# A change to a kernel

A Trainium2 kernel in Tile for eight cores. Each change is traced through the code before it is run; then its result is given, and at the end why.

## The inputs

From the reference program:

~~~python
D_MODEL = 2048
BATCH = 1
SEQ = 256
DEPTH = 1
ATT_HEAD_DIM = 64
ATT_Q_HEADS = 16
ATT_KV_HEADS = 4
ATT_GROUP = ATT_Q_HEADS // ATT_KV_HEADS
WINDOW = 128
ATT_BLOCK = WINDOW
ATT_WIDTH = ATT_Q_HEADS * ATT_HEAD_DIM
KV_WIDTH = ATT_KV_HEADS * ATT_HEAD_DIM
POOL_WINDOWS = (2, 4, 8, 16)
POOL_GROUPS = len(POOL_WINDOWS)
POOL_WIDTH = D_MODEL // 2
POOL_GROUP_DIM = POOL_WIDTH // POOL_GROUPS
D_INNER = D_MODEL
SSM_HEAD_DIM = 64
SSM_HEADS = D_INNER // SSM_HEAD_DIM
SSM_GROUPS = 4
HEADS_PER_GROUP = SSM_HEADS // SSM_GROUPS
D_STATE = 128
CONV_K = 4
CHUNK = 128
CONV_CH = D_INNER + 2 * SSM_GROUPS * D_STATE
N_BRANCH = 3
D_FF = -(-8 * D_MODEL // (3 * 256)) * 256
EPS = 1e-6
IN_WIDTHS = (ATT_WIDTH, KV_WIDTH, KV_WIDTH, POOL_WIDTH, D_INNER, CONV_CH, SSM_HEADS, N_BRANCH * D_MODEL)
IN_COLS = sum(IN_WIDTHS)
kernel_name = 'hybrid_gated_swa_pool_ssd_block'
_drawn_inputs = setup_float32
def setup_float32(seed: int = 0) -> dict:
    key = jax.random.key(0)
    ks = jax.random.split(key, 24)
    f32 = jnp.float32
    def nrm(k, shape, scale):
        return jax.random.normal(k, shape, f32) * scale
    dt0 = jnp.exp(jax.random.uniform(ks[6], (DEPTH, SSM_HEADS), f32, np.log(1e-3), np.log(1e-1)))
    dt_bias = dt0 + jnp.log(-jnp.expm1(-dt0))
    a_log = jnp.log(jax.random.uniform(ks[7], (DEPTH, SSM_HEADS), f32, 1.0, 16.0))
    return {
        'x': nrm(ks[0], (BATCH, SEQ, D_MODEL), 1.0),
        'ln1_w': 1.0 + nrm(ks[1], (DEPTH, D_MODEL), 0.05),
        'w_in': nrm(ks[2], (DEPTH, D_MODEL, IN_COLS), D_MODEL ** -0.5),
        'attn_sink': nrm(ks[3], (DEPTH, ATT_Q_HEADS), 0.5),
        'conv_w': nrm(ks[4], (DEPTH, CONV_K, CONV_CH), CONV_K ** -0.5),
        'conv_b': nrm(ks[5], (DEPTH, CONV_CH), 0.02),
        'dt_bias': dt_bias,
        'a_log': a_log,
        'd_skip': 1.0 + nrm(ks[8], (DEPTH, SSM_HEADS), 0.1),
        'ssm_norm_w': 1.0 + nrm(ks[9], (DEPTH, D_INNER), 0.05),
        'pool_w': nrm(ks[10], (DEPTH, POOL_GROUPS, POOL_GROUP_DIM, POOL_GROUP_DIM), POOL_GROUP_DIM ** -0.5),
        'pool_scale': 1.0 + nrm(ks[11], (DEPTH, POOL_WIDTH), 0.1),
        'w_attn_br': nrm(ks[12], (DEPTH, ATT_WIDTH, D_MODEL), ATT_WIDTH ** -0.5),
        'w_pool_br': nrm(ks[13], (DEPTH, POOL_WIDTH, D_MODEL), POOL_WIDTH ** -0.5),
        'w_ssm_br': nrm(ks[14], (DEPTH, D_INNER, D_MODEL), D_INNER ** -0.5),
        'w_out': nrm(ks[15], (DEPTH, D_MODEL, D_MODEL), D_MODEL ** -0.5),
        'ln2_w': 1.0 + nrm(ks[16], (DEPTH, D_MODEL), 0.05),
        'w_gate_up': nrm(ks[17], (DEPTH, D_MODEL, 2 * D_FF), D_MODEL ** -0.5),
        'w_down': nrm(ks[18], (DEPTH, D_FF, D_MODEL), D_FF ** -0.5),
        'final_w': 1.0 + nrm(ks[19], (D_MODEL,), 0.05),
    }
def setup_float32(seed=0):
    import zlib
    import numpy as np
    out = dict(_drawn_inputs(seed))
    spreads = {}
    factors = {'attn_sink': 8.0, 'conv_b': 4.188}
    for name, (base, spread) in spreads.items():
        noise = np.random.default_rng([zlib.crc32(name.encode()), seed]).standard_normal(out[name].shape)
        drawn = base * np.exp(spread * noise) if base else spread * noise
        out[name] = __import__('jax').numpy.asarray(drawn.astype(out[name].dtype))
    for name, factor in factors.items():
        out[name] = (out[name] * factor).astype(out[name].dtype)
    return out
def setup_inputs():
    return {k: jnp.asarray(v).astype(jnp.bfloat16) for k, v in setup_float32(0).items()}
~~~

## The kernel

This version passes the check below. Parts that the changes do not touch are left out, as marked.

~~~python
import numpy as np
import ml_dtypes
from concourse import mybir
import concourse.bass as bass
from concourse.replica_groups import PhysicalAddress, get_dma_mask_from_physical, logical_to_physical_core_id
ALL = ("core_a", "core_b", "hbm")
P = 128
BF = mybir.dt.bfloat16
F32 = mybir.dt.float32
ACTF = mybir.ActivationFunctionType
OP = mybir.AluOpType
EPS = 1e-6
NEG = -1e30
def input_shard_spec():
    return {
        "w_attn_br": (None, None, ALL),
        "w_pool_br": (None, None, ALL),
        "w_ssm_br": (None, None, ALL),
        "w_out": (None, None, ALL),
        "w_down": (None, None, ALL),
        "ln2_w": (None, ALL),
        "ssm_norm_w": (None, ALL),
# ... lines 23 to 31 left out
    ident = (i == j).astype(np.float32)
    tri = (i <= j).astype(np.float32)
# ... lines 34 to 42 left out
def kernel(tc, ins, outs):
    nc = tc.nc
    T = nc.tensor
    V = nc.vector
    A = nc.scalar
    G = nc.gpsimd
    S = nc.sync
# ... lines 50 to 53 left out
    pid = nc.sync.partition_id()
    pidg = nc.gpsimd.partition_id()
    pidv = nc.vector.partition_id()
    ds = bass.ds
# ... lines 58 to 63 left out
    ):
        def ps(shape=(P, 512), dt=F32, tag="ps"):
            return pp.tile(list(shape), dt, name=tag, tag=tag, bufs=5 if tag == "ps" else 3)
        def wtile(name, cols, tag=None, k=16):
            return wp.tile([P, k, cols], BF, name=name, tag=tag or name)
        cst = cp.tile([P, 8 * P], BF, name="cst")
        ident = cst[:, 0:128]
        tri = cst[:, 128:256]
        lst = cst[:, 256:384]
        mask_s = cst[:, 384:512]
        amask = cst[:, 512:896]
        ones = cst[:, 896:1024]
        A.dma_start(out=cst[:, 0:256], in_=ctab[:, :])
        vr1 = cp.tile([16, P], BF, name="vr1")
        G.dma_start(out=vr1[:], in_=ins["ln1_w"][0].rearrange("(k p) -> k p", p=P))
        sqd = cp.tile([P, 2], F32, name="sqd")
        V.memset(sqd[:, 0:1], 1.0)
        V.memset(ones, 1.0)
        epsc = cp.tile([P, 1], F32, name="epsc")
        V.memset(epsc[:], EPS)
        eps4 = cp.tile([P, 1], F32, name="eps4")
        V.memset(eps4[:], 4 * EPS)
        A.activation(sqd[:, 1:2], sqd[:, 0:1], ACTF.Sqrt)
        zw = cp.tile([P, 256], BF, name="zw", tag="fw")
        V.memset(zw[:], 0.0)
        pairv = pidv // 2
        zs = cp.tile([P, 2], BF, name="zs")
        V.tensor_copy(zs[:], zw[:, ds(pairv * 2, 2)])
        pwm = ps((P, 256), tag="pj")
        def warm(n):
            for i in range(n):
                T.matmul(pwm[:], ones, zw[:], start=True, stop=True)
        warm(11)
        x_sb = kp.tile([P, 2, 2048], BF, name="x_sb", tag="big", bufs=1)
# ... lines 98 to 100 left out
        par = pid % 2
        def load(dst, src, pieces):
            n = src.shape[1] // pieces
            for i in range(pieces):
                S.dma_start(out=dst[:, i * n:(i + 1) * n, :], in_=src[:, i * n:(i + 1) * n, :])
        def load_x(c):
            S.dma_start(out=x_sb[:, :, c * 512:(c + 1) * 512], in_=xr_[:, :, c * 512:(c + 1) * 512])
        w_xs = wtile("w_xs", 256, "s0")
        def load_xs(c):
            S.dma_start(out=w_xs[:, 4 * c:4 * c + 4, :], in_=win[:, 4 * c:4 * c + 4, ds(pid * 256 + 4608, 256)])
# ... lines 111 to 124 left out
        def load_g(br):
            load(w_g[br], win[:, :, ds(pid * 256 + (7712 + br * 2048), 256)], 4)
# ... lines 127 to 132 left out
        w_q = wtile("w_q", 128)
        load(w_q, win[:, :, ds(pid * 128, 128)], 4)
        load_g(2)
        pw = cp.tile([P, 2, 128], BF, name="pw")
        S.dma_start(out=pw[:], in_=ins["pool_w"][0][ds(pair, 1), :, ds(par * 128, 128)].rearrange("o (h p) d -> p (o h) d", p=P))
        hj = cp.tile([P, 8], BF, name="hj")
        holds = {}
        for nm in ("w_pb", "w_s1"):
            holds[nm] = wtile("hold_" + nm, 256, nm, 8)
            G.memset(holds[nm][:, 0, 0:1], 0.0)
        wgu_ = ins["w_gate_up"][0].rearrange("(k p) c -> p k c", p=P)
        nhalf = cp.tile([P, 8], F32, name="nhalf")
        G.memset(nhalf[:], -0.5)
        vra = cp.tile([15, P], BF, name="vra")
        vrb = cp.tile([5, P], BF, name="vrb")
# ... lines 148 to 151 left out
        for jj in range(2):
            G.dma_start(out=vra[4 * jj:4 * jj + 4, :], in_=cw[:, ds(pidg * 256 + 128 * jj, 128)])
        G.dma_start(out=vra[12:14, :], in_=cb_[0, ds(pidg * 256, 256)].rearrange("(j p) -> j p", p=P))
        G.dma_start(out=vra[8:12, :], in_=cw[:, ds(bcg_off, 128)])
        G.dma_start(out=vra[14:15, :], in_=cb_[:, ds(bcg_off, 128)])
        smalls = cp.tile([P, 14], BF, name="smalls")
        G.dma_start(out=smalls[:, 0:4], in_=ins["dt_bias"][0].partition_broadcast(P))
        G.dma_start(out=smalls[:, 4:8], in_=ins["a_log"][0].partition_broadcast(P))
        G.dma_start(out=smalls[:, 8:12], in_=ins["d_skip"][0].partition_broadcast(P))
        G.dma_start(out=smalls[:, 12:14], in_=ins["attn_sink"][0].partition_broadcast(P))
        G.dma_start(out=vrb[0:2, :], in_=ins["ssm_norm_w"][0].rearrange("(j p) -> j p", p=P))
        G.dma_start(out=vrb[2:4, :], in_=ins["ln2_w"][0].rearrange("(j p) -> j p", p=P))
        G.dma_start(out=vrb[4:5, :], in_=ins["pool_scale"][:, ds(pidg * 128, 128)])
        band = cp.tile([P, 384], BF, name="band")
        G.dma_start(out=band[:], in_=btab[ds(pairg, 1), :, :].rearrange("o p c -> (o p) c"))
        xr = kp.tile([P, 3, 260], BF, name="xr")
        G.memset(xr[:, :, 0:3], 0.0)
        pwd = cp.tile([P, 1], F32, name="pwd")
        G.tensor_tensor(pwd[:], nhalf[:, 1:2], nhalf[:, 0:1], OP.pow)
        G.tensor_scalar(lst, tri, -1.0, 1.0, OP.mult, OP.add)
        G.tensor_scalar(mask_s, lst, NEG, None, OP.mult)
        G.tensor_tensor(cst[:, 640:768], tri, ident, OP.subtract)
        G.tensor_scalar(cst[:, 512:640], cst[:, 640:768], NEG, None, OP.mult)
        G.tensor_scalar(cst[:, 640:768], cst[:, 640:768], -NEG, NEG, OP.mult, OP.add)
        G.tensor_copy(cst[:, 768:896], cst[:, 512:640])
        def gbuf(name, shape, dt=BF):
            return cp.tile(shape, dt, name=name, tag=name)
        hT = cp.tile([P, 16, 256], BF, name="hT", tag="hT")
        BC = gbuf("BC", [P, 2, 256])
        ap_g = gbuf("ap_g", [P, 2, 8, 256])
        attg = ap_g[:, 0]
        ppl = gbuf("ppl", [P, 2, 256])
        kvx = gbuf("kvx", [P, 2, 128])
        ymg = ap_g[:, 1]
        ssmg = gbuf("ssmg", [P, 8, 512])
        mrgg = gbuf("mrgg", [P, 2, 8, 2, 128])
        h2g = gbuf("h2g", [P, 2, 8, 2, 128])
        ssqg = gbuf("ssqg", [P, 8, 2], F32)
        sq2g = gbuf("sq2g", [P, 8, 2], F32)
        sq3g = gbuf("sq3g", [P, 2, 8], F32)
        shared = [BC[:], attg, ppl[:], kvx[:], ymg, ssmg[:], ssqg[:], *[g[:, th].rearrange("p r j t -> p r (j t)") for g in (mrgg, h2g) for th in range(2)], sq2g[:]]
        AGP = "R p f -> S p R f"
        with tc.collective(replica_groups=[list(range(8))], shared_outs=shared, sems=len(shared)) as cc:
            free_sems = list(cc.sems)
            def gather(dst, src):
                s = free_sems.pop(0)
                inc = cc.remote_dma_broadcast_einops(dst, src, remote_sem=s, repeat=AGP)
                cc.wait_inc(s, inc, acquire=[dst])
            def pair_exchange(dst, src):
                s = free_sems.pop(0)
                n = 0
                for arm in tc.SwitchCoreId([mybir.EngineType.Pool], n=128):
                    rank = arm.logical % 8
                    me = int(arm) % 128
                    n = 0
                    for r in (rank ^ 1, rank):
                        to = logical_to_physical_core_id(arm.logical - rank + r, arm.node_id_4)
                        pa = PhysicalAddress.from_phys(to, node_id=arm.node_id_4)
                        mask = get_dma_mask_from_physical(me, to)
                        n += mask.bit_count()
                        cc.remote_dma(dst[:, rank % 2], src, remote_sem=s, pid=pa.pnc, routing_id=pa.rid, dma_engine_mask=mask)
                cc.wait_inc(s, n, acquire=[dst])
            ss1 = kp.tile([P, 2, 4], F32, name="ss1")
            ln1c = cp.tile([P, 16], F32, name="ln1c")
            pxs = ps((P, 2, 256), tag="pj")
            def pair_mm(p, wt, k0, k1):
                for k in range(k0, k1):
                    for j in range(2):
                        T.matmul(p[:, j, :], wt[:, k, j * 128:(j + 1) * 128], hT[:, k, :], start=(k == 0 and j == 0), stop=(k == 15 and j == 1))
            def stats(c):
                cs = slice(c * 512, (c + 1) * 512)
                junka = kp.tile([P, 512], BF, name="junka", tag="j1")
                A.activation(junka[:], x_sb[:, 0, cs], ACTF.Square, accum_out=ss1[:, 0, c:c + 1])
                junkv = kp.tile([P, 512], BF, name="junkv", tag="j2")
                V.scalar_tensor_tensor(junkv[:], x_sb[:, 1, cs], 1.0, x_sb[:, 1, cs], OP.mult, OP.mult,
                                       accum_out=ss1[:, 1, c:c + 1])
            pts = {}
            def transp(c):
                pts[c] = [ps((P, 2, 256), BF) for _ in range(2)]
                for kk in range(4):
                    for b in range(2):
                        k = c * 4 + kk
                        T.transpose(pts[c][kk // 2][:, kk % 2, b * 128:(b + 1) * 128], x_sb[:, b, k * 128:(k + 1) * 128], ident)
            def evac(c):
                V.tensor_tensor(hT[:, c * 4:c * 4 + 2, :], pts[c][0][:], ln1c[:, c * 4:c * 4 + 2].unsqueeze(2).to_broadcast([P, 2, 256]), OP.mult)
                for kk in range(2, 4):
                    k = c * 4 + kk
                    A.activation(hT[:, k, :], pts[c][1][:, kk - 2, :], ACTF.Copy, scale=ln1c[:, k:k + 1])
            pv = ps((P, 64), BF, tag="pj")
# ... lines 241 to 257 left out
            def diag_rows(name, r, n):
                hi = kp.tile([P, n, 128], BF, name=name + "h", tag="dgh")
                lo = kp.tile([P, n, 128], BF, name=name + "l", tag="dgl")
                for b in range(n):
                    V.tensor_scalar(hi[:, b, :], ident, r[:, b:b + 1], None, OP.mult)
                    V.scalar_tensor_tensor(lo[:, b, :], ident, r[:, b:b + 1], hi[:, b, :], OP.mult, OP.subtract)
                return hi, lo
            def bcast_rows(hi, lo):
                p = ps((P, 256))
                T.matmul(p[:], ones, hi[:], start=True, stop=False)
                T.matmul(p[:], ones, lo[:], start=False, stop=True)
                return p
            ms = kp.tile([P, 2], F32, name="ms")
            V.tensor_reduce(ms[:], ss1[:], mybir.AxisListType.X, OP.add)
            sd = kp.tile([P, 2], F32, name="sd")
            A.activation(sd[:], ms[:], ACTF.Sqrt, bias=epsc[:], scale=1.0 / 2048)
            rstd1 = kp.tile([P, 2], F32, name="rstd1")
# ... lines 275 to 278 left out
            pz = ps((P, 2, 256), tag="pj")
            pair_mm(pz, w_z, 0, 4)
            prb = bcast_rows(dh, dl)
            r1B = kp.tile([P, 256], F32, name="r1B")
# ... lines 283 to 285 left out
            vca = cp.tile([P, 16], F32, name="vca")
            V.tensor_copy(vca[:, 0:15], pva[:, 0:15])
            hv = cp.tile([P, 16], F32, name="hv")
            V.tensor_scalar(hv[:, 0:15], vca[:, 0:15], 0.5, None, OP.mult)
            def r1x(n):
                return r1B[:].unsqueeze(1).to_broadcast([P, n, 256])
            V.tensor_tensor(xr[:, 0:2, 3:259], pxs[:], r1x(2), OP.mult)
            def proj(wt, c0=0, m=128):
                p = ps((P, 256), tag="pj")
                for k in range(16):
                    T.matmul(p[0:m, :], wt[:, k, c0:c0 + m], hT[:, k, :], start=(k == 0), stop=(k == 15))
                return p
            xcT = kp.tile([P, 3, 256], BF, name="xcT")
            def conv(i, E):
                acc = kp.tile([P, 256], F32, name="acc", tag=f"acc{i}")
                E.tensor_scalar(acc[:], xr[:, i, 0:256], hv[:, 4 * i:4 * i + 1], hv[:, 12 + i:13 + i], OP.mult, OP.add)
                for kk in range(1, 4):
                    E.scalar_tensor_tensor(acc[:], xr[:, i, kk:kk + 256], hv[:, 4 * i + kk:4 * i + kk + 1], acc[:], OP.mult, OP.add)
                th = kp.tile([P, 256], BF, name="thc", bufs=2)
                A.activation(th[:], acc[:], ACTF.Tanh)
                E.scalar_tensor_tensor(xcT[:, i, :], th[:], 1.0, acc[:], OP.add, OP.mult)
            conv(0, V)
            zp = kp.tile([P, 2, 256], F32, name="zp")
            V.tensor_tensor(zp[:], pz[:], r1x(2), OP.mult)
            thz = kp.tile([P, 2, 256], BF, name="thz")
            A.activation(thz[:], zp[:], ACTF.Tanh, scale=0.5)
            conv(1, V)
            zz = kp.tile([P, 2, 256], F32, name="zz", tag="f2z")
# ... lines 314 to 318 left out
            gate = cp.tile([P, 3, 2, 256], BF, name="gate")
            def gate_pair(br):
                pg = ps((P, 2, 256), tag="pj")
                pair_mm(pg, w_g[br], 0, 16)
                gp = kp.tile([P, 2, 256], F32, name="gp2", tag="zp")
                V.tensor_tensor(gp[:], pg[:], r1x(2), OP.mult)
                A.activation(gate[:, br], gp[:], ACTF.Tanh, scale=0.5)
            gate_pair(0)
            gate_pair(1)
            A.preload_act_table_set("natural_log_exp_and_others")
            pvb = ps((P, 64), BF)
            T.transpose(pvb[:, 0:5], vrb[:], ident[0:5, 0:5])
            vcb = cp.tile([P, 12], F32, name="vcb")
            V.tensor_copy(vcb[:, 0:5], pvb[:, 0:5])
            dcol = cp.tile([P, 2], F32, name="dcol")
            V.tensor_copy(dcol[0:64, :], smalls[0:64, 8:12:2])
            V.tensor_copy(dcol[64:128, :], smalls[64:128, 9:12:2])
            nsk = cp.tile([P, 2, 2], F32, name="nsk")
            V.tensor_scalar(nsk[:], smalls[:, 12:14].unsqueeze(2).to_broadcast([P, 2, 2]), -1.0, None, OP.mult)
            aexp = cp.tile([P, 4], F32, name="aexp")
            A.activation(aexp[:], smalls[:, 4:8], ACTF.Exp)
            xsl = cp.tile([P, 2, 256], BF, name="xsl")
            V.tensor_copy(xsl[:], x_sb[:, :, ds(pidv * 256, 256)])
            id2 = cp.tile([P, P], BF, name="id2")
            V.tensor_scalar(id2[:], ident, 2.0, None, OP.mult)
            kvm = kp.tile([P, 2, 64], BF, name="kvm")
            u_sb = kp.tile([P, 2, 128], BF, name="u_sb")
            dtr = kp.tile([P, 2, 4], F32, name="dtr")
            pf = [ps((P, 196), tag="pj") for _ in range(2)]
            for c in range(4):
                for b in range(2):
                    for k in range(4 * c, 4 * c + 4):
                        T.matmul(pf[b][:], hT[:, k, b * 128:(b + 1) * 128], w_f2[:, k, :], start=(k == 0), stop=(k == 15))
            px = ps((P, 2, 256), BF)
            for b in range(2):
                for j in range(2):
                    T.transpose(px[:, b, j * 128:(j + 1) * 128], xcT[:, j, b * 128:(b + 1) * 128], ident)
            pb = ps((P, 128), BF)
            T.transpose(pb[:], BC[:, 0, 0:128], ident)
            pcb = ps((P, 2, 128))
            for b in range(2):
                T.matmul(pcb[:, b, :], BC[:, 0, b * 128:(b + 1) * 128], BC[:, 1, b * 128:(b + 1) * 128], start=True, stop=True)
            for b in range(2):
                V.scalar_tensor_tensor(dtr[:, b, :], pf[b][:, 192:196], rstd1[:, b:b + 1], smalls[:, 0:4], OP.mult, OP.add)
            ab = kp.tile([P, 8], F32, name="ab")
            dtf = dtr[:].rearrange("p b h -> p (b h)")
            V.scalar_tensor_tensor(ab[:], dtf, -1.0, dtf, OP.mult, OP.max)
            ex = kp.tile([P, 8], F32, name="ex")
            A.activation(ex[:], ab[:], ACTF.Exp, scale=-1.0)
            lg = kp.tile([P, 8], F32, name="lg")
            A.activation(lg[:], ex[:], ACTF.Ln, bias=1.0)
            for b in range(2):
                V.tensor_scalar(kvm[:, b, :], pf[b][:, 0:64], rstd1[:, b:b + 1], None, OP.mult)
            pair_exchange(kvx[:], kvm[:].rearrange("p b c -> p (b c)"))
            for b in range(2):
                A.activation(u_sb[:, b, :], pf[b][:, 64:192], ACTF.Copy, scale=rstd1[:, b:b + 1])
            dt_ = kp.tile([P, 2, 4], F32, name="dt_")
            V.scalar_tensor_tensor(dt_[:].rearrange("p b h -> p (b h)"), dtf, 0.0, lg[:], OP.max, OP.add)
            dta = kp.tile([P, 2, 4], BF, name="dta")
            for b in range(2):
                V.scalar_tensor_tensor(dta[:, b, :], dt_[:, b, :], -1.0, aexp[:], OP.mult, OP.mult)
            R = []
            for b, E in ((0, V), (1, G)):
                r = kp.tile([P, 4, 128], BF, name=f"R{b}", tag=f"R{b}")
                E.tensor_tensor(r[:], tri.unsqueeze(1).to_broadcast([P, 4, 128]), dta[:, b, :].unsqueeze(2).to_broadcast([P, 4, 128]), OP.mult)
                R.append(r)
            cbs = kp.tile([P, 2, 128], BF, name="cbs")
            V.tensor_copy(cbs[:], pcb[:])
            b_nat = kp.tile([P, 128], BF, name="b_nat")
            A.copy(b_nat[:], pb[:])
            pq = ps((P, 256), tag="pj")
            def q_mm(k0, k1):
                for k in range(k0, k1):
                    T.matmul(pq[:], w_q[:, k, :], hT[:, k, :], start=(k == 0), stop=(k == 15))
            q_mm(0, 8)
            pm = ps()
            T.matmul(pm[:, 0:256], u_sb[:, 0, :], band[:, 0:256], start=True, stop=False)
            T.matmul(pm[:, 128:256], u_sb[:, 1, :], band[:, 256:384], start=False, stop=True)
            mixT = kp.tile([P, 256], BF, name="mixT")
            A.copy(mixT[:], pm[:, 0:256])
            A.copy(hj[:, 4:5], holds["w_pb"][:, 0, 0:1])
            w_pb = wtile("w_pb", 256, k=8)
            load(w_pb, ins["w_pool_br"][0].rearrange("(k p) c -> p k c", p=P), 2)
            w_ab = wtile("w_ab", 256, k=8)
            load(w_ab, ins["w_attn_br"][0].rearrange("(k p) c -> p k c", p=P), 2)
            wsv = ins["w_ssm_br"][0].rearrange("(k p) c -> p k c", p=P)
            w_s0 = wtile("w_s0", 256, k=8)
            load(w_s0, wsv[:, 0:8, :], 2)
            pair_exchange(ppl[:], mixT[:])
            xdt = kp.tile([P, 2, 4, 64], BF, name="xdt")
            for b in range(2):
                V.tensor_tensor(xdt[:, b], px[:, b, :].rearrange("p (h c) -> p h c", c=64),
                                dt_[:, b, :].unsqueeze(2).to_broadcast([P, 4, 64]), OP.mult)
            q_mm(8, 16)
            qT = kp.tile([P, 256], BF, name="qT")
            V.scalar_tensor_tensor(qT[:], pq[:], 0.125, r1B[:], OP.mult, OP.mult)
            pde = ps((P, 4))
            T.matmul(pde[:], lst, dta[:, 0, :], start=True, stop=True)
            dte = kp.tile([P, 4], F32, name="dte")
            A.activation(dte[:], pde[:], ACTF.Exp)
            D = []
            for b in range(2):
                pse = ps((P, 4, 128))
                T.matmul(pse[:], lst, R[b][:], start=True, stop=False)
                T.matmul(pse[:], ident, mask_s.unsqueeze(1).to_broadcast([P, 4, 128]), start=False, stop=True)
                dec = kp.tile([P, 4, 128], BF, name=f"dec{b}")
                A.activation(dec[:], pse[:], ACTF.Exp)
                D.append(dec)
            pac = ps((P, 4, 128))
            T.matmul(pac[:], ones, R[1][:], start=True, stop=True)
            eac = kp.tile([P, 4, 128], BF, name="eac")
            pkt = ps((P, 256), BF)
            for h in range(2):
                for b in range(2):
                    T.transpose(pkt[h * 64:h * 64 + 64, b * 128:(b + 1) * 128], kvx[:, 1, b * 64:(b + 1) * 64], ident)
            kT = kp.tile([P, 256], BF, name="kT")
            A.copy(kT[:], pkt[:])
            A.activation(eac[:], pac[:], ACTF.Exp)
            xw = kp.tile([P, 4, 64], BF, name="xw")
            V.tensor_tensor(xw[:], xdt[:, 0], dte[:].unsqueeze(2).to_broadcast([P, 4, 64]), OP.mult)
            M = []
            for b in range(2):
                m = kp.tile([P, 4, 128], BF, name=f"M{b}", tag=f"R{b}")
                V.tensor_tensor(m[:], D[b][:], cbs[:, b, :].unsqueeze(1).to_broadcast([P, 4, 128]), OP.mult)
                M.append(m)
            cts = kp.tile([P, 4, 128], BF, name="cts")
            V.tensor_tensor(cts[:], eac[:], BC[:, 1, 128:256].unsqueeze(1).to_broadcast([P, 4, 128]), OP.mult)
            pst = ps((P, 256))
            T.matmul(pst[:], b_nat[:], xw[:].rearrange("p h c -> p (h c)"), start=True, stop=True)
            prev = kp.tile([P, 256], BF, name="prev")
            A.copy(prev[:], pst[:])
            psc = []
            for h in range(2):
                p = ps()
                T.matmul(p[:, 0:384], ident, amask, start=True, stop=False)
                hs = slice(h * 64, h * 64 + 64)
                T.matmul(p[:, 0:128], qT[hs, 0:128], kT[hs, 0:128], start=False, stop=False)
                T.matmul(p[:, 128:384], qT[hs, 128:256], kT[hs, 0:256], start=False, stop=True)
                psc.append(p)
            py = ps((P, 2, 256))
            for j in range(2):
                for b in range(2):
                    for hh_ in range(2):
# ... lines 462 to 464 left out
                        if b == 1:
                            T.matmul(o, prev[:, h * 64:(h + 1) * 64], cts[:, h, :], start=False, stop=True)
            def g2_mm(p, j, k0, k1):
                for k in range(k0, k1):
                    T.matmul(p[:], w_g[2][:, k, j * 128:(j + 1) * 128], hT[:, k, :], start=(k == 0), stop=(k == 15))
# ... lines 470 to 472 left out
            ym = kp.tile([P, 256], BF, name="ym")
            A.activation(ym[:], pym[:], ACTF.Copy, scale=vcb[:, 4:5])
            gather(ymg, ym[:])
            pg0 = ps((P, 256), tag="pj")
            g2_mm(pg0, 0, 0, 16)
            mx = kp.tile([P, 2, 2], F32, name="mx")
            sk = kp.tile([P, 2, 2], F32, name="sk")
            den = kp.tile([P, 2, 2], F32, name="den")
            nmx = kp.tile([P, 2, 2], F32, name="nmx")
            pr = kp.tile([P, 2, 384], BF, name="pr")
# ... lines 483 to 491 left out
            esk = kp.tile([P, 2, 2], F32, name="esk")
            A.activation(esk[:], sk[:], ACTF.Exp)
            ys = kp.tile([P, 2, 256], F32, name="ys", tag="f1y")
            gT = kp.tile([P, 2, 256], BF, name="gT")
            gn = kp.tile([P, 2, 256], BF, name="gn")
# ... lines 497 to 502 left out
            sqt = kp.tile([P, 2, 256], BF, name="sqt")
            A.activation(sqt[:], gT[:], ACTF.Square)
            V.tensor_tensor(den[:], den[:], esk[:], OP.add)
            rin = kp.tile([P, 2, 2], F32, name="rin")
            V.reciprocal(rin[:], den[:])
            pr2 = kp.tile([P, 2, 384], BF, name="pr2")
            for h in range(2):
                V.tensor_scalar(pr2[:, h, 0:128], pr[:, h, 0:128], rin[:, h, 0:1], None, OP.mult)
                V.tensor_scalar(pr2[:, h, 128:384], pr[:, h, 128:384], rin[:, h, 1:2], None, OP.mult)
            pg1 = ps((P, 256), tag="pj")
            g2_mm(pg1, 1, 0, 8)
            psq = ps((P, 2))
# ... lines 515 to 517 left out
            ssq = kp.tile([P, 2], F32, name="ssq")
            A.copy(ssq[:], psq[:])
            gather(ssqg[:], ssq[:])
            ppt = ps((P, 6, 128), BF)
            for h in range(2):
                for c in range(3):
                    T.transpose(ppt[:, h * 3 + c, :], pr2[:, h, c * 128:(c + 1) * 128], ident)
            pT = kp.tile([P, 6, 128], BF, name="pT")
            V.tensor_copy(pT[:], ppt[:])
            g2_mm(pg1, 1, 8, 16)
            pat = ps((P, 256))
            for h in range(2):
                o = slice(h * 64, h * 64 + 64)
                T.matmul(pat[o, 0:128], kvx[:, 0, 0:64], pT[:, 3 * h, :], start=True, stop=True)
                T.matmul(pat[o, 128:256], kvx[:, 0, 0:64], pT[:, 3 * h + 1, :], start=True, stop=False)
                T.matmul(pat[o, 128:256], kvx[:, 0, 64:128], pT[:, 3 * h + 2, :], start=False, stop=True)
            attT = kp.tile([P, 256], BF, name="attT")
            A.copy(attT[:], pat[:])
            gather(attg, attT[:])
            A.copy(hj[:, 5:6], holds["w_s1"][:, 0, 0:1])
            w_s1 = wtile("w_s1", 256, k=8)
            load(w_s1, wsv[:, 8:16, :], 2)
            w_o = wtile("w_o", 256, "s0")
            load(w_o, ins["w_out"][0].rearrange("(k p) c -> p k c", p=P), 4)
            g01 = wtile("g01", 256, "f2", 8)
            load(g01, wgu_[:, 0:8, ds(pid * 704, 256)], 2)
            mA = kp.tile([P, 2, 256], F32, name="mA", tag="f1y")
            mB = kp.tile([P, 2, 256], F32, name="mB", tag="f2z")
            def branch(w, rhs):
                p = ps((P, 2, 256))
                for j in range(2):
                    for r in range(8):
                        T.matmul(p[:, j, :], w[:, r, j * 128:(j + 1) * 128], rhs[:, r, :], start=(r == 0), stop=(r == 7))
                return p
            p = branch(w_pb, ymg)
            gps = []
            for pgx in (pg0, pg1):
                gp = kp.tile([P, 256], F32, name="gp", bufs=2)
                V.tensor_tensor(gp[:], pgx[:], r1B[:], OP.mult)
                gps.append(gp)
            gs = kp.tile([P, 4, 2], F32, name="gs")
            V.tensor_tensor(gs[:], ssqg[:, 0::2, :], ssqg[:, 1::2, :], OP.add)
            lgs = kp.tile([P, 8], F32, name="lgs")
            A.activation(lgs[:], gs[:].rearrange("p g b -> p (g b)"), ACTF.Ln, bias=eps4[:], scale=1.0 / 512)
            grs = kp.tile([P, 8], F32, name="grs")
            A.activation(grs[:], lgs[:], ACTF.Exp, scale=-0.5)
            rB = kp.tile([P, 4, 256], BF, name="rB")
            dgs = []
            for g2 in range(2):
                dg = kp.tile([P, 4, 128], BF, name="dg", bufs=2)
                for q in range(4):
                    V.tensor_scalar(dg[:, q, :], ident, grs[:, g2 * 4 + q:g2 * 4 + q + 1], None, OP.mult)
                dgs.append(dg)
            for g2 in range(2):
                prb = ps((P, 4, 128))
                T.matmul(prb[:], ones, dgs[g2][:], start=True, stop=True)
                A.copy(rB[:, 2 * g2:2 * g2 + 2, :], prb[:].rearrange("p (g b) t -> p g (b t)", b=2))
            for j in range(2):
                A.activation(gate[:, 2, j, :], gps[j][:], ACTF.Tanh, scale=0.5)
            V.scalar_tensor_tensor(mA[:], gate[:, 1], 1.0, p[:], OP.add, OP.mult)
            p = branch(w_ab, attg)
            po = [ps((P, 2, 128), tag="pj") for _ in range(2)]
            for th in range(2):
                for j in range(2):
                    T.matmul(po[th][:, j, :], xsl[:, th, j * 128:(j + 1) * 128], id2[:], start=(j == 0), stop=False)
            ssn = kp.tile([P, 16, 256], BF, name="ssn", tag="big", bufs=1)
            ssv = ssmg[:].rearrange("p r (j t) -> p (r j) t", j=2)
            for g in range(4):
                V.tensor_tensor(ssn[:, 4 * g:4 * g + 4, :], ssv[:, 4 * g:4 * g + 4, :], rB[:, g, :].unsqueeze(1).to_broadcast([P, 4, 256]), OP.mult)
            V.scalar_tensor_tensor(mB[:], gate[:, 0], 1.0, p[:], OP.add, OP.mult)
            V.tensor_tensor(mA[:], mA[:], mB[:], OP.add)
            mT = kp.tile([P, 2, 2, 128], BF, name="mT")
            for th in range(2):
                ts = slice(th * 128, th * 128 + 128)
                p = ps((P, 2, 128))
                for j in range(2):
                    for r in range(16):
                        T.matmul(p[:, j, :], (w_s0 if r < 8 else w_s1)[:, r % 8, j * 128:(j + 1) * 128], ssn[:, r, ts], start=(r == 0), stop=(r == 15))
                V.scalar_tensor_tensor(mB[:, :, ts], gate[:, 2, :, ts], 1.0, p[:], OP.add, OP.mult)
                V.tensor_tensor(mT[:, th], mA[:, :, ts], mB[:, :, ts], OP.add)
                if th == 0:
                    V.tensor_tensor(hj[:, 3:4], mT[:, 0, 0, 0:1], w_q[:, 0, 0:1], OP.mult)
                    g01b = wtile("g01b", 256, "w_q", 8)
                    load(g01b, wgu_[:, 8:16, ds(pid * 704, 256)], 2)
                gather(mrgg[:, th].rearrange("p r j t -> p r (j t)"), mT[:, th].rearrange("p j t -> p (j t)"))
            hold1 = wtile("hold1", 256, "u01", 8)
            V.memset(hold1[:, 0, 0:1], 0.0)
            V.tensor_tensor(hj[:, 0:1], mT[:, 1, 0, 0:1], hold1[:, 0, 0:1], OP.mult)
            u01a = wtile("u01a", 256, "u01", 8)
            load(u01a, wgu_[:, 0:8, ds(pid * 704 + 5632, 256)], 2)
            h2 = kp.tile([P, 2, 2, 128], BF, name="h2")
            x2 = kp.tile([P, 2, 2, 128], BF, name="x2")
            sq2 = kp.tile([P, 2, 2, 128], BF, name="sq2")
            ln2b = vcb[:, 2:4].unsqueeze(2).to_broadcast([P, 2, 128])
            for th in range(2):
                for j in range(2):
                    for k in range(16):
                        T.matmul(po[th][:, j, :], w_o[:, k, j * 128:(j + 1) * 128], mrgg[:, th, k // 2, k % 2, :], start=False, stop=(j == 1 and k == 15))
                V.tensor_tensor(h2[:, th], po[th][:], ln2b, OP.mult)
                gather(h2g[:, th].rearrange("p r j t -> p r (j t)"), h2[:, th].rearrange("p j t -> p (j t)"))
                A.activation(sq2[:, th], po[th][:], ACTF.Square)
                A.activation(x2[:, th], po[th][:], ACTF.Copy, scale=0.5)
            hold3 = wtile("hold3", 256, "u01b", 8)
            V.memset(hold3[:, 0, 0:1], 0.0)
            V.tensor_tensor(hj[:, 1:2], h2[:, 1, 0, 0:1], hold3[:, 0, 0:1], OP.mult)
            u01b = wtile("u01b", 256, "u01b", 8)
            load(u01b, wgu_[:, 8:16, ds(pid * 704 + 5632, 256)], 2)
            psq2 = ps((P, 2))
            for b in range(2):
                for j in range(2):
                    T.matmul(psq2[:, b:b + 1], sq2[:, b, j, :], ones[:, 0:1], start=(j == 0), stop=(j == 1))
            ssq2 = kp.tile([P, 2], F32, name="ssq2")
            V.tensor_copy(ssq2[:], psq2[:])
            gather(sq2g[:], ssq2[:])
            gru = wtile("gru", 1024, "L")
            load(gru[:, :, 0:448], wgu_[:, :, ds(pid * 704 + 256, 448)], 8)
            load(gru[:, :, 512:960], wgu_[:, :, ds(pid * 704 + 5632 + 256, 448)], 8)
            gr = gru[:, :, 0:512]
            ur = gru[:, :, 512:1024]
            wd = ins["w_down"][0].rearrange("(r q) c -> q r c", r=8)
            dn01 = wtile("dn01", 256, "s0")
            dn = [dn01[:, 0:8], dn01[:, 8:16], None, None, None]
            load(dn[0], wd[0:128, :, :], 2)
            load(dn[1], wd[128:256, :, :], 2)
            def load_dn(f, tag, gate_ap):
                V.tensor_tensor(hj[:, 2 + f:3 + f], gate_ap, dn_old[tag][:, 0, 0:1], OP.mult)
                dn[f] = wtile(f"dn{f}", 256, tag, k=8)
                load(dn[f], wd[f * 128:(f + 1) * 128, :, :], 2)
            dn_old = {"w_s0": w_s0, "w_s1": w_s1, "w_pb": w_pb}
            x3t = kp.tile([P, 2, 8, 256], BF, name="x3t", tag="big", bufs=1)
            G.memset(x3t[:], 0.0)
            G.memset(sq3g[:], 0.0)
            def gproj(wt, c0):
                p = ps((P, 256), tag="pj")
                for k in range(16):
                    w = wt[k // 8][:, k % 8, c0:c0 + 128] if isinstance(wt, tuple) else wt[:, k, c0:c0 + 128]
                    T.matmul(p[:].rearrange("p (h t) -> p h t", h=2), w, h2g[:, :, k // 2, k % 2, :], start=(k == 0), stop=(k == 15))
                return p
            pgs = [ps((P, 256)) for _ in range(2)]
            for th in range(2):
                for f in range(2):
                    for k in range(16):
                        T.matmul(pgs[f][:, th * 128:th * 128 + 128], (g01 if k < 8 else g01b)[:, k % 8, f * 128:f * 128 + 128], h2g[:, th, k // 2, k % 2, :], start=(k == 0), stop=(k == 15))
            r2a = kp.tile([P, 2], F32, name="r2a")
            V.tensor_reduce(r2a[:], sq2g[:].rearrange("p r b -> p b r"), mybir.AxisListType.X, OP.add)
            V.tensor_scalar(r2a[:], r2a[:], 1.0 / 2048, 4 * EPS, OP.mult, OP.add)
            r2 = kp.tile([P, 2], F32, name="r2")
            G.tensor_tensor(r2[:], r2a[:], nhalf[:, 0:2], OP.pow)
            dh, dl = diag_rows("d2", r2, 2)
            pu0 = gproj((u01a, u01b), 0)
            prb = bcast_rows(dh, dl)
            r2B = kp.tile([P, 256], F32, name="r2B")
            A.copy(r2B[:], prb[:])
            r2H = kp.tile([P, 256], F32, name="r2H")
            A.activation(r2H[:], prb[:], ACTF.Copy, scale=0.5)
            actg = []
            for i, t in enumerate(("ap_g", "hT", "ssmg")):
                at = cp.tile([P, 2, 8, 256], BF, name=f"act{i}", tag=t)
# ... lines 676 to 678 left out
        with tc.collective(replica_groups=[list(range(8))], shared_outs=shared2, sems=len(shared2) + 1, stream="ffn") as cc:
            free_sems = list(cc.sems)
            def gate_act(pg, n):
                gs_ = kp.tile([P, 256], BF, name="gs_", bufs=3)
                V.tensor_tensor(gs_[0:n, :], pg, r2B[0:n, :], OP.mult)
                th = kp.tile([P, 256], BF, name="thf", bufs=2)
                A.activation(th[0:n, :], gs_[0:n, :], ACTF.Tanh, scale=0.5)
                a1 = kp.tile([P, 256], BF, name="a1", bufs=4)
                V.scalar_tensor_tensor(a1[0:n, :], th[0:n, :], 1.0, gs_[0:n, :], OP.add, OP.mult)
                return a1
            def up_act(a1, pu, n, ft):
                us = kp.tile([P, 256], BF, name="us", bufs=3)
                V.tensor_tensor(us[0:n, :], pu, r2H[0:n, :], OP.mult)
                ac = kp.tile([P, 256], BF, name="ac", bufs=4)
                V.tensor_tensor(ac[0:n, :], a1[0:n, :], us[0:n, :], OP.mult)
                gather(actg[ft][0:n], ac[0:n, :])
                return ac
            a1s = [gate_act(pgs[f][:], 128) for f in range(2)]
            up_act(a1s[0], pu0[:], 128, 0)
            up_act(a1s[1], gproj((u01a, u01b), 128)[:], 128, 1)
            a1s = []
            for f in range(3):
                pg = gproj(gr, f * 128)
                a1s.append(gate_act(pg[:], 128))
            G.tensor_copy(gru[:, :, 448:512], gru[:, :, 896:960])
            ac = up_act(a1s[0], gproj(ur, 0)[:], 128, 2)
            load_dn(2, "w_s0", ac[:, 0:1])
            load_dn(3, "w_s1", ac[:, 1:2])
            p5 = gproj(gr, 384)
            a1 = gate_act(p5[0:64, :], 64)
            up_act(a1, p5[64:128, :], 64, 5)
            for f in range(1, 3):
                pu = gproj(ur, f * 128)
                ac = up_act(a1s[f], pu[:], 128, 2 + f)
                if f == 1:
                    V.tensor_tensor(hj[:, 7:8], ac[:, 0:1], w_bc[:, 0, 0:1], OP.mult)
                    dn5 = wtile("dn5", 256, "w_bc", k=4)
                    S.dma_start(out=dn5[0:64], in_=wd[640:704, 0::2, :])
                    S.dma_start(out=dn5[64:128], in_=wd[640:704, 1::2, :])
                    load_dn(4, "w_pb", ac[:, 0:1])
            S.dma_start(out=actg[5][64:128, 0::2, :], in_=actg[5][0:64, 1::2, :])
            fw = cp.tile([P, 256], BF, name="fw", tag="fw")
# ... lines 721 to 723 left out
            for b in range(2):
                for j in range(2):
                    T.matmul(pd[b][:, j * 128:(j + 1) * 128], x2[:, b, j, :], ident, start=(j == 0), stop=False)
            outv = out[0].rearrange("(b p) d -> b p d", p=P)
            ot2 = cp.tile([P, 2, 2048], BF, name="ot2", tag="mrgg")
# ... lines 729 to 743 left out
            def finish(b):
                t3 = kp.tile([P, 1], F32, name="t3", bufs=2)
                V.tensor_reduce(t3[:], sq3g[:, b, :], mybir.AxisListType.X, OP.add)
                s3 = kp.tile([P, 1], F32, name="s3f", bufs=2)
                A.activation(s3[:], t3[:], ACTF.Sqrt, bias=epsc[:], scale=1.0 / 2048)
                r3 = kp.tile([P, 1], F32, name="r3", bufs=2)
# ... lines 750 to 755 left out
                A.dma_start(out=outv[b][:, 1536:2048], in_=ot2[:, b, 1536:2048])
            def down(b, f, last=False):
                bs = slice(b * 128, (b + 1) * 128)
                if f == 5:
                    for q in range(4):
                        T.matmul(pd[b][:], actg[5][:, 2 * q, bs], dn5[:, q, :], start=False, stop=False)
                else:
                    for r in range(8):
                        T.matmul(pd[b][:], actg[f][:, r, bs], dn[f][:, r, :], start=False, stop=(last and r == 7))
# ... lines 765 to 767 left out
            for b in range(2):
                down(b, 5)
                down(b, 4, True)
                y3 = kp.tile([P, 256], BF, name="y3", bufs=2)
                V.tensor_tensor(y3[:], pd[b][:], fw[:], OP.mult)
                s3 = kp.tile([P, 1], F32, name="s3", bufs=2)
                junk = kp.tile([P, 256], BF, name="junk3", bufs=2)
# ... lines 775 to 779 left out
~~~

## The check

Each version is built for the chip and then run in the instruction-level simulator with its race detector on. The run must end, and the outputs must be finite and agree with the reference within bounds. A version can fail by a data race, a semaphore race, a deadlock, NaN or inf, wrong values, a read of memory that it has not written, or a refusal by the build. The simulator fills memory that was never written with NaN and refuses most reads of bytes that still belong to an earlier tile. Tile gives a tile its slot at its first write; tiles of one tag take their slots in the order in which the code first writes them, while other ready work may be reordered; a deadlock over slots is found when the kernel is built.

## Change 1, to the kernel above

~~~diff
--- before.py
+++ after.py
@@ -169,7 +169,6 @@
         pwd = cp.tile([P, 1], F32, name="pwd")
         G.tensor_tensor(pwd[:], nhalf[:, 1:2], nhalf[:, 0:1], OP.pow)
         G.tensor_scalar(lst, tri, -1.0, 1.0, OP.mult, OP.add)
-        G.tensor_scalar(mask_s, lst, NEG, None, OP.mult)
         G.tensor_tensor(cst[:, 640:768], tri, ident, OP.subtract)
         G.tensor_scalar(cst[:, 512:640], cst[:, 640:768], NEG, None, OP.mult)
         G.tensor_scalar(cst[:, 640:768], cst[:, 640:768], -NEG, NEG, OP.mult, OP.add)
@@ -349,10 +348,15 @@
                 for b in range(2):
                     for k in range(4 * c, 4 * c + 4):
                         T.matmul(pf[b][:], hT[:, k, b * 128:(b + 1) * 128], w_f2[:, k, :], start=(k == 0), stop=(k == 15))
+            for b in range(2):
+                A.activation(u_sb[:, b, :], pf[b][:, 64:192], ACTF.Copy, scale=rstd1[:, b:b + 1])
             px = ps((P, 2, 256), BF)
             for b in range(2):
                 for j in range(2):
                     T.transpose(px[:, b, j * 128:(j + 1) * 128], xcT[:, j, b * 128:(b + 1) * 128], ident)
+            pm = ps()
+            T.matmul(pm[:, 0:256], u_sb[:, 0, :], band[:, 0:256], start=True, stop=False)
+            T.matmul(pm[:, 128:256], u_sb[:, 1, :], band[:, 256:384], start=False, stop=True)
             pb = ps((P, 128), BF)
             T.transpose(pb[:], BC[:, 0, 0:128], ident)
             pcb = ps((P, 2, 128))
@@ -370,30 +374,11 @@
             for b in range(2):
                 V.tensor_scalar(kvm[:, b, :], pf[b][:, 0:64], rstd1[:, b:b + 1], None, OP.mult)
             pair_exchange(kvx[:], kvm[:].rearrange("p b c -> p (b c)"))
-            for b in range(2):
-                A.activation(u_sb[:, b, :], pf[b][:, 64:192], ACTF.Copy, scale=rstd1[:, b:b + 1])
             dt_ = kp.tile([P, 2, 4], F32, name="dt_")
             V.scalar_tensor_tensor(dt_[:].rearrange("p b h -> p (b h)"), dtf, 0.0, lg[:], OP.max, OP.add)
             dta = kp.tile([P, 2, 4], BF, name="dta")
             for b in range(2):
                 V.scalar_tensor_tensor(dta[:, b, :], dt_[:, b, :], -1.0, aexp[:], OP.mult, OP.mult)
-            R = []
-            for b, E in ((0, V), (1, G)):
-                r = kp.tile([P, 4, 128], BF, name=f"R{b}", tag=f"R{b}")
-                E.tensor_tensor(r[:], tri.unsqueeze(1).to_broadcast([P, 4, 128]), dta[:, b, :].unsqueeze(2).to_broadcast([P, 4, 128]), OP.mult)
-                R.append(r)
-            cbs = kp.tile([P, 2, 128], BF, name="cbs")
-            V.tensor_copy(cbs[:], pcb[:])
-            b_nat = kp.tile([P, 128], BF, name="b_nat")
-            A.copy(b_nat[:], pb[:])
-            pq = ps((P, 256), tag="pj")
-            def q_mm(k0, k1):
-                for k in range(k0, k1):
-                    T.matmul(pq[:], w_q[:, k, :], hT[:, k, :], start=(k == 0), stop=(k == 15))
-            q_mm(0, 8)
-            pm = ps()
-            T.matmul(pm[:, 0:256], u_sb[:, 0, :], band[:, 0:256], start=True, stop=False)
-            T.matmul(pm[:, 128:256], u_sb[:, 1, :], band[:, 256:384], start=False, stop=True)
             mixT = kp.tile([P, 256], BF, name="mixT")
             A.copy(mixT[:], pm[:, 0:256])
             A.copy(hj[:, 4:5], holds["w_pb"][:, 0, 0:1])
@@ -405,6 +390,20 @@
             w_s0 = wtile("w_s0", 256, k=8)
             load(w_s0, wsv[:, 0:8, :], 2)
             pair_exchange(ppl[:], mixT[:])
+            R = []
+            for b, E in ((0, V), (1, G)):
+                r = kp.tile([P, 4, 128], BF, name=f"R{b}", tag=f"R{b}")
+                E.tensor_tensor(r[:], tri.unsqueeze(1).to_broadcast([P, 4, 128]), dta[:, b, :].unsqueeze(2).to_broadcast([P, 4, 128]), OP.mult)
+                R.append(r)
+            cbs = kp.tile([P, 2, 128], BF, name="cbs")
+            V.tensor_tensor(cbs[:], pcb[:], tri.unsqueeze(1).to_broadcast([P, 2, 128]), OP.mult)
+            b_nat = kp.tile([P, 128], BF, name="b_nat")
+            A.copy(b_nat[:], pb[:])
+            pq = ps((P, 256), tag="pj")
+            def q_mm(k0, k1):
+                for k in range(k0, k1):
+                    T.matmul(pq[:], w_q[:, k, :], hT[:, k, :], start=(k == 0), stop=(k == 15))
+            q_mm(0, 8)
             xdt = kp.tile([P, 2, 4, 64], BF, name="xdt")
             for b in range(2):
                 V.tensor_tensor(xdt[:, b], px[:, b, :].rearrange("p (h c) -> p h c", c=64),
@@ -419,8 +418,7 @@
             D = []
             for b in range(2):
                 pse = ps((P, 4, 128))
-                T.matmul(pse[:], lst, R[b][:], start=True, stop=False)
-                T.matmul(pse[:], ident, mask_s.unsqueeze(1).to_broadcast([P, 4, 128]), start=False, stop=True)
+                T.matmul(pse[:], lst, R[b][:], start=True, stop=True)
                 dec = kp.tile([P, 4, 128], BF, name=f"dec{b}")
                 A.activation(dec[:], pse[:], ACTF.Exp)
                 D.append(dec)
@@ -543,13 +541,14 @@
             load(g01, wgu_[:, 0:8, ds(pid * 704, 256)], 2)
             mA = kp.tile([P, 2, 256], F32, name="mA", tag="f1y")
             mB = kp.tile([P, 2, 256], F32, name="mB", tag="f2z")
-            def branch(w, rhs):
-                p = ps((P, 2, 256))
+            def branch(w, rhs, ts):
+                n = ts.stop - ts.start
+                p = ps((P, 2, n))
                 for j in range(2):
                     for r in range(8):
-                        T.matmul(p[:, j, :], w[:, r, j * 128:(j + 1) * 128], rhs[:, r, :], start=(r == 0), stop=(r == 7))
+                        T.matmul(p[:, j, :], w[:, r, j * 128:(j + 1) * 128], rhs[:, r, ts], start=(r == 0), stop=(r == 7))
                 return p
-            p = branch(w_pb, ymg)
+            p = branch(w_pb, ymg, slice(0, 256))
             gps = []
             for pgx in (pg0, pg1):
                 gp = kp.tile([P, 256], F32, name="gp", bufs=2)
@@ -575,20 +574,23 @@
             for j in range(2):
                 A.activation(gate[:, 2, j, :], gps[j][:], ACTF.Tanh, scale=0.5)
             V.scalar_tensor_tensor(mA[:], gate[:, 1], 1.0, p[:], OP.add, OP.mult)
-            p = branch(w_ab, attg)
             po = [ps((P, 2, 128), tag="pj") for _ in range(2)]
             for th in range(2):
                 for j in range(2):
                     T.matmul(po[th][:, j, :], xsl[:, th, j * 128:(j + 1) * 128], id2[:], start=(j == 0), stop=False)
             ssn = kp.tile([P, 16, 256], BF, name="ssn", tag="big", bufs=1)
             ssv = ssmg[:].rearrange("p r (j t) -> p (r j) t", j=2)
-            for g in range(4):
+            def ssn_mul():
+              for g in range(4):
                 V.tensor_tensor(ssn[:, 4 * g:4 * g + 4, :], ssv[:, 4 * g:4 * g + 4, :], rB[:, g, :].unsqueeze(1).to_broadcast([P, 4, 256]), OP.mult)
-            V.scalar_tensor_tensor(mB[:], gate[:, 0], 1.0, p[:], OP.add, OP.mult)
-            V.tensor_tensor(mA[:], mA[:], mB[:], OP.add)
             mT = kp.tile([P, 2, 2, 128], BF, name="mT")
             for th in range(2):
                 ts = slice(th * 128, th * 128 + 128)
+                p = branch(w_ab, attg, ts)
+                if th == 0:
+                    ssn_mul()
+                V.scalar_tensor_tensor(mB[:, :, ts], gate[:, 0, :, ts], 1.0, p[:], OP.add, OP.mult)
+                V.tensor_tensor(mA[:, :, ts], mA[:, :, ts], mB[:, :, ts], OP.add)
                 p = ps((P, 2, 128))
                 for j in range(2):
                     for r in range(16):
@@ -615,13 +617,14 @@
                         T.matmul(po[th][:, j, :], w_o[:, k, j * 128:(j + 1) * 128], mrgg[:, th, k // 2, k % 2, :], start=False, stop=(j == 1 and k == 15))
                 V.tensor_tensor(h2[:, th], po[th][:], ln2b, OP.mult)
                 gather(h2g[:, th].rearrange("p r j t -> p r (j t)"), h2[:, th].rearrange("p j t -> p (j t)"))
+                if th == 0:
+                    hold3 = wtile("hold3", 256, "u01b", 8)
+                    V.memset(hold3[:, 0, 0:1], 0.0)
+                    V.tensor_tensor(hj[:, 1:2], h2[:, 0, 0, 0:1], hold3[:, 0, 0:1], OP.mult)
+                    u01b = wtile("u01b", 256, "u01b", 8)
+                    load(u01b, wgu_[:, 8:16, ds(pid * 704 + 5632, 256)], 2)
                 A.activation(sq2[:, th], po[th][:], ACTF.Square)
                 A.activation(x2[:, th], po[th][:], ACTF.Copy, scale=0.5)
-            hold3 = wtile("hold3", 256, "u01b", 8)
-            V.memset(hold3[:, 0, 0:1], 0.0)
-            V.tensor_tensor(hj[:, 1:2], h2[:, 1, 0, 0:1], hold3[:, 0, 0:1], OP.mult)
-            u01b = wtile("u01b", 256, "u01b", 8)
-            load(u01b, wgu_[:, 8:16, ds(pid * 704 + 5632, 256)], 2)
             psq2 = ps((P, 2))
             for b in range(2):
                 for j in range(2):
@@ -653,18 +656,19 @@
                     w = wt[k // 8][:, k % 8, c0:c0 + 128] if isinstance(wt, tuple) else wt[:, k, c0:c0 + 128]
                     T.matmul(p[:].rearrange("p (h t) -> p h t", h=2), w, h2g[:, :, k // 2, k % 2, :], start=(k == 0), stop=(k == 15))
                 return p
-            pgs = [ps((P, 256)) for _ in range(2)]
+            pgs = [ps((P, 256)) for _ in range(4)]
             for th in range(2):
-                for f in range(2):
+                for f in range(4):
                     for k in range(16):
-                        T.matmul(pgs[f][:, th * 128:th * 128 + 128], (g01 if k < 8 else g01b)[:, k % 8, f * 128:f * 128 + 128], h2g[:, th, k // 2, k % 2, :], start=(k == 0), stop=(k == 15))
+                        w = ((g01, g01b), (u01a, u01b))[f // 2][k // 8]
+                        T.matmul(pgs[f][:, th * 128:th * 128 + 128], w[:, k % 8, (f % 2) * 128:(f % 2) * 128 + 128],
+                                 h2g[:, th, k // 2, k % 2, :], start=(k == 0), stop=(k == 15))
             r2a = kp.tile([P, 2], F32, name="r2a")
             V.tensor_reduce(r2a[:], sq2g[:].rearrange("p r b -> p b r"), mybir.AxisListType.X, OP.add)
             V.tensor_scalar(r2a[:], r2a[:], 1.0 / 2048, 4 * EPS, OP.mult, OP.add)
             r2 = kp.tile([P, 2], F32, name="r2")
             G.tensor_tensor(r2[:], r2a[:], nhalf[:, 0:2], OP.pow)
             dh, dl = diag_rows("d2", r2, 2)
-            pu0 = gproj((u01a, u01b), 0)
             prb = bcast_rows(dh, dl)
             r2B = kp.tile([P, 256], F32, name="r2B")
             A.copy(r2B[:], prb[:])
@@ -694,8 +698,8 @@
                 gather(actg[ft][0:n], ac[0:n, :])
                 return ac
             a1s = [gate_act(pgs[f][:], 128) for f in range(2)]
-            up_act(a1s[0], pu0[:], 128, 0)
-            up_act(a1s[1], gproj((u01a, u01b), 128)[:], 128, 1)
+            up_act(a1s[0], pgs[2][:], 128, 0)
+            up_act(a1s[1], pgs[3][:], 128, 1)
             a1s = []
             for f in range(3):
                 pg = gproj(gr, f * 128)
~~~

### Trace

1. Hunks in the diff's order.
   - (a) Drops the write of `mask_s`, `cst[:, 384:512]`.
   - (b) Moves `u_sb` and `pm` ahead of `pb` and `pcb` (tag "ps", 5 banks; `pf` in tag "pj", 3 banks).
   - (c) Moves `R`, `cbs`, `b_nat`, `pq` after `pair_exchange(ppl...)`; `cbs` becomes a product with `tri`.
   - (d) `pse` loses its mask matmul.
   - (e) `branch` takes `ts`; the attention branch runs per `th`, with `mA` and `mB` in halves and `ssn_mul` called at th 0.
   - (f) `hold3`/`u01b` (tag "u01b") move into th 0.
   - (g) `pgs` grows from 2 to 4 tiles; `pu0` goes; `up_act` reads `pgs[2]` and `pgs[3]`.

2. Does anything read the unwritten `mask_s`? Its printed reader was `T.matmul(pse[:], ident, mask_s...)`, deleted in (d). `amask` starts at column 512 and its three blocks are still written from `tri`, `ident` and each other. `lst` is still written. No printed reader of columns 384:512 remains.

3. Is the mask replaced correctly? `lst[i,s]` is 1 for i > s, and `R[i,h,t]` is `dta[i,h]` for i <= t. So `pse[s,h,t]` sums `dta` over s < i <= t. For s=5, t=7 that is i=6,7, as before. For s=7, t=5 it is empty: 0, so `dec` is 1 where it used to be 0. Then `m = D[b] * cbs`, and the new `cbs[s,b,t]` is `pcb[s,t]*tri[s,t]`, zero at s=7, t=5. `pcb` has B as stationary and C as moving operand, so its partition is s and its column is t, matching `tri`. On the diagonal `tri` is 1 and the sum is 0, as before. All sums are nonpositive because `dta` is minus a product of positives, so exp cannot overflow. M is unchanged.

4. Is `pse` still one complete group? One matmul with start and stop both True over 4*128 = 512 fp32 columns, exactly one bank. All columns are overwritten, so no old bits count.

5. Is the new `cbs` legal? Input 0 is PSUM, input 1 is SBUF `tri` broadcast to [P,2,128], output SBUF bf16. The Trainium skill's PSUM page allows a Vector instruction one PSUM tensor input; there is one.

6. Who writes what the moved `pm` reads? `u_sb` comes from `pf[b][:, 64:192]` and `rstd1`, both produced above; `band` was loaded long before. `u_sb` is allocated above its new use. The first matmul clears and writes columns 0:256; the second adds on 128:256, whose bits are set. Same sums.

7. Can the "ps" slots lock here? First writes run px, pm, pb, pcb, pde: five tiles after `pvb` is released by its copy to `vcb`. `pse` for b=0 then needs one back. `pm` leaves at `mixT`, `pb` at `b_nat`, `pcb` at `cbs`, `px` at `xdt`; none of these needs `pse`. `pq` takes the third "pj" slot beside the two `pf`, whose readers need no `pq`. No cycle.

8. Does moving `R[1]` on GpSimd behind the `ppl` exchange make a cross-core cycle? The `ppl` send needs `mixT`, hence `pm`, `u_sb`, `pf`, and none reads `R`. Every core can send before it needs its own R. The semaphore pops stay in order: kvx, ppl, ymg. `R[1]` still precedes its readers `pse` and `pac`, and `M1`, which reuses tag R1, waits for them.

9. `branch` by halves. First call: `slice(0,256)` gives n=256, identical to the old one. For th 0, ts=0:128, p is [P,2,128] and `rhs[:, r, ts]` is [P,128]; th 1 takes 128:256. Each j group ends before the next j's start clears the bits, and the clear leaves data alone. `mB[:, :, ts]` gets the attention product, is added to `mA[:, :, ts]`, then is overwritten by the ssm product, then `mT[:, th]` reads both. Halves do not overlap, and each half's add precedes its overwrite on the same tile, which Tile tracks. `mA` is whole from the pool branch before th 0.

10. Is `ssn` complete when read? `ssn_mul()` runs at th 0 before the ssm matmuls, covering 4 groups of 4 rows by all 256 columns, so th 1 also finds them. Its inputs `ssv` and `rB` are written above. Slot "big" still passes from `x_sb` after `xsl`.

11. PSUM here: each p is released by its Vector read, and `po` holds two "pj" slots, the second free once `gps` has read `pg0`/`pg1`. Those reads precede and depend on nothing from `po`.

12. (f): does the earlier load destroy live bytes or lock? `hold3`'s memset takes slot "u01b"; any earlier occupant's declaration may be in left-out lines, but the matmul weight still read afterwards at th 1 is `w_o`, tag "s0". `hj[:, 1:2]` now reads `h2[:, 0, ...]`, written by the preceding Vector multiply, so `hold3` is released and the load follows. That `h2` needs `w_o` and `mrgg`, neither loaded behind `u01b` on SP. `hj` column 1 has no other printed writer. No cycle.

13. (g): four `pgs` plus `prb` is five "ps" tiles. Is a sixth alive? `psq2` was first written earlier and leaves at `V.tensor_copy(ssq2[:], psq2[:])`, whose inputs are x2-side squares, not `pgs`. The th-loop p tiles have left by then. So pgs 0..3 take four banks and `prb` the fifth. `gate_act` needs `r2B`, which needs only `prb`, so `pgs` are released. The line declaring `pd` is left out; its first matmuls stand after `gate_act` and `up_act` have read all four, so they can find slots.

14. Values of `pgs[2]`, `pgs[3]`: f=2 selects `(u01a,u01b)[k // 8]`, columns 0:128; f=3 columns 128:256; k=0 uses u01a row 0, k=8 u01b row 0, k=15 row 7. Column order is th*128+t, matching the `(h t)` layout of the old `gproj`. At th 1, start=True clears the bank's bits only; the finished th 0 columns keep data and are not accumulated again. Each tile is [P,256] fp32, 1 KiB, in its own bank. `up_act` multiplies one PSUM input by `r2H`, legal.

15. Does PE wait on itself here? `pgs` at th 0 waits for `u01b`, gated by h2 of th 0, issued earlier on PE. `sq2g` depends on `psq2`, ahead of `pgs`. `dh`/`dl` need no `pgs`. The order holds.

16. Weighing: the riskiest points are the full five-bank set at `prb`, closed by the `ssq2` copy releasing `psq2`, and the removed mask, closed by `tri` in `cbs`. SBUF size does not grow. No fault is found, so the forecast is that the version passes, with residual doubt from left-out lines.

Verdict before the run: it passes the check (chance of passing: 88 in 100).

### Result

The version passed the check.

## Why change 1 passed

A near version read memory that it had not written, or went out of bounds:

~~~text
concourse.bass_interp.WorkerFailure: Worker process crashed during simulation: 1 (exit code 1), 2 (exit code 1), 3 (exit code 1), 4 (exit code 1), 5 (exit code 1), 6 (exit code 1), 7 (exit code 1), 8 (exit code 1)
Worker 1 raised RuntimeError: Attempt to read data for sbuf tensor u_sb_799 (id: 79) accessed memory that's uninitialized
(The other workers' errors are in this exception's `raised`, and on stderr.)
~~~

From that version to this one:

~~~diff
--- before.py
+++ after.py
@@ -349,4 +349,6 @@
                     for k in range(4 * c, 4 * c + 4):
                         T.matmul(pf[b][:], hT[:, k, b * 128:(b + 1) * 128], w_f2[:, k, :], start=(k == 0), stop=(k == 15))
+            for b in range(2):
+                A.activation(u_sb[:, b, :], pf[b][:, 64:192], ACTF.Copy, scale=rstd1[:, b:b + 1])
             px = ps((P, 2, 256), BF)
             for b in range(2):
@@ -366,6 +368,4 @@
             dtf = dtr[:].rearrange("p b h -> p (b h)")
             V.scalar_tensor_tensor(ab[:], dtf, -1.0, dtf, OP.mult, OP.max)
-            for b in range(2):
-                A.activation(u_sb[:, b, :], pf[b][:, 64:192], ACTF.Copy, scale=rstd1[:, b:b + 1])
             ex = kp.tile([P, 8], F32, name="ex")
             A.activation(ex[:], ab[:], ACTF.Exp, scale=-1.0)
~~~

The place most easily broken is the moved read of `u_sb`. Change 1 lifts `T.matmul(pm[:, 0:256], u_sb[:, 0, :], band[:, 0:256], start=True, stop=False)` to just after the `px` transposes. Tile derives a read-after-write edge only from a write that the code has already issued, so the write must stand earlier in program order. Here it does: `A.activation(u_sb[:, b, :], pf[b][:, 64:192], ACTF.Copy, scale=rstd1[:, b:b + 1])` was lifted too, directly after the `pf` matmuls, and its inputs `pf[b]` and `rstd1` exist by then.

In the near version those two lines stood after the `ab` computation. It stopped with `sbuf tensor u_sb_799` "accessed memory that's uninitialized". The diff between the two versions moves only that write, so the `pm` matmuls stood where they stand now, between the `px` transposes and `pb`, ahead of it. The message names the tensor, not the reader, but those matmuls are its only printed readers. With no earlier writer, nothing made the matmul wait.

The dropped `mask_s` is the other risk. Its only printed reader went with it, and `cbs` is now multiplied by `tri`, so entries where `dec` became 1 are zeroed. The rule on unwritten bytes comes from the message and the stated check, the ordering from how Tile tracks accesses.

On a chip. No chip run of this version is shown, and a pass in the simulator leaves that open.

The trace in hindsight. The forecast was right. Step 6 decided it: it asked who writes what the moved `pm` reads and found the inputs of that write, `pf` and `rstd1`, "both produced above". That the write itself was lifted with `pm`, which the near version lacked, stands only in step 1 (b). Step 3 closed the mask by values. Step 7 holds: `px`, `pm`, `pb`, `pcb` and `pde` are five new "ps" tiles after `pvb`, and `pse` for b=0 can get a slot back because the readers that the step lists do not need `pse`. Step 12 rested partly on left-out lines for any earlier occupant of "u01b", and step 13 on the one declaring `pd`; the pass settles both for the build and simulator.

To carry over. When a change lifts a matmul to an earlier place, check that the instruction writing each of its operands still stands above it, since Tile orders a read only behind writes already issued; when it drops a mask, check that some later step, here the product with `tri`, zeroes the same entries.
